# A change to a kernel

A Trainium2 kernel in raw Bass. Each change is traced through the code before it is run; then its result is given, and at the end why.

## The inputs

From the reference program:

~~~python
D_MODEL = 1024
BATCH = 1
SEQ = 512
DEPTH = 1
DEC_BATCH = 8
DEC_SEQ = 4
PAST_LEN = 1024
PAGE_SIZE = 128
HEAD_DIM = 64
N_Q_HEADS = 8
N_KV_HEADS = 2
Q_PER_KV = N_Q_HEADS // N_KV_HEADS
WINDOW = 128
ATTN_BLOCK = 128
ATTN_WIDTH = N_Q_HEADS * HEAD_DIM
KV_WIDTH = N_KV_HEADS * HEAD_DIM
CONV_WIDTH = D_MODEL // 4
CONV_K = 3
N_MEM = 256
N_MEM_HEADS = 4
MEM_WIDTH = N_MEM_HEADS * HEAD_DIM
MIX_WIDTH = ATTN_WIDTH + CONV_WIDTH + MEM_WIDTH
IN_WIDTH = ATTN_WIDTH + 2 * KV_WIDTH + 3 * CONV_WIDTH + MEM_WIDTH
N_EXPERTS = 32
TOP_K = 4
D_FF = D_MODEL
SWIGLU_LIMIT = 7.0
SWIGLU_ALPHA = 1.702
MOE_BLOCK = 128
EPS = 1e-5
ATTN_SCALE = HEAD_DIM ** -0.5
kernel_name = "hybrid_swa_shortconv_memxattn_moe_step"
_drawn_inputs = setup_inputs
def setup_inputs(seed: int = 0) -> dict:
    key = jax.random.key(seed)
    ks = jax.random.split(key, 24)
    f32 = jnp.float32
    win_len = min(WINDOW, PAST_LEN)
    def nrm(k, shape, scale):
        return jax.random.normal(k, shape, f32) * scale
    return {
        'x_prompt': nrm(ks[0], (BATCH, SEQ, D_MODEL), 1.0),
        'x_sample': nrm(ks[1], (DEC_BATCH, DEC_SEQ, D_MODEL), 1.0),
        'mem_prompt': nrm(ks[2], (BATCH, N_MEM, D_MODEL), 1.0),
        'cache_win_k': nrm(ks[3], (DEPTH, DEC_BATCH, win_len, N_KV_HEADS, HEAD_DIM), 1.0),
        'cache_win_v': nrm(ks[4], (DEPTH, DEC_BATCH, win_len, N_KV_HEADS, HEAD_DIM), 1.0),
        'state_conv': nrm(ks[5], (DEPTH, DEC_BATCH, CONV_K - 1, CONV_WIDTH), 1.0),
        'cache_mem_k': nrm(ks[6], (DEPTH, DEC_BATCH, N_MEM, N_MEM_HEADS, HEAD_DIM), 1.0),
        'cache_mem_v': nrm(ks[7], (DEPTH, DEC_BATCH, N_MEM, N_MEM_HEADS, HEAD_DIM), 1.0),
        'g_attn_norm': 1.0 + nrm(ks[8], (DEPTH, D_MODEL), 0.01),
        'w_in': nrm(ks[9], (DEPTH, D_MODEL, IN_WIDTH), D_MODEL ** -0.5),
        'conv_w': nrm(ks[10], (DEPTH, CONV_K, CONV_WIDTH), CONV_K ** -0.5),
        'attn_sinks': nrm(ks[11], (DEPTH, N_Q_HEADS), 0.5),
        'g_mem_norm': 1.0 + nrm(ks[12], (DEPTH, D_MODEL), 0.01),
        'w_mem_kv': nrm(ks[13], (DEPTH, D_MODEL, 2 * MEM_WIDTH), D_MODEL ** -0.5),
        'g_mix_out': 1.0 + nrm(ks[14], (DEPTH, MIX_WIDTH), 0.01),
        'w_out': nrm(ks[15], (DEPTH, MIX_WIDTH, D_MODEL), MIX_WIDTH ** -0.5),
        'g_ffn_norm': 1.0 + nrm(ks[16], (DEPTH, D_MODEL), 0.01),
        'w_router': nrm(ks[17], (DEPTH, D_MODEL, N_EXPERTS), D_MODEL ** -0.5),
        'b_router': nrm(ks[18], (DEPTH, N_EXPERTS), 0.01),
        'w_gate_up': nrm(ks[19], (DEPTH, N_EXPERTS, D_MODEL, 2 * D_FF), D_MODEL ** -0.5),
        'b_gate_up': nrm(ks[20], (DEPTH, N_EXPERTS, 2 * D_FF), 0.01),
        'w_down': nrm(ks[21], (DEPTH, N_EXPERTS, D_FF, D_MODEL), D_FF ** -0.5),
        'b_down': nrm(ks[22], (DEPTH, N_EXPERTS, D_MODEL), 0.01),
        'g_final': 1.0 + nrm(ks[23], (D_MODEL,), 0.01),
    }
def setup_inputs(seed=0):
    import zlib
    import numpy as np
    out = dict(_drawn_inputs(seed))
    spreads = {}
    factors = {'g_mem_norm': 2.885, 'b_gate_up': 8.0, 'b_down': 8.0, 'g_final': 5.795}
    for name, (base, spread) in spreads.items():
        noise = np.random.default_rng([zlib.crc32(name.encode()), seed]).standard_normal(out[name].shape)
        drawn = base * np.exp(spread * noise) if base else spread * noise
        out[name] = __import__('jax').numpy.asarray(drawn.astype(out[name].dtype))
    for name, factor in factors.items():
        out[name] = (out[name] * factor).astype(out[name].dtype)
    return out
~~~

## The kernel

This version passes the check below. Parts that the changes do not touch are left out, as marked.

~~~python
from contextlib import ExitStack
import numpy as np
import concourse.bass as bass
from concourse import mybir
F32 = mybir.dt.float32
F32R = mybir.dt.float32r
I32 = mybir.dt.int32
U32 = mybir.dt.uint32
ALU = mybir.AluOpType
ACT = mybir.ActivationFunctionType
AX = mybir.AxisListType
P = 128
D = 1024
KD = D // P
# ... lines 15 to 21 left out
NE, TOPK = 32, 4
# ... lines 23 to 28 left out
CAP = 104
EXTRA = 20
FROM_TABLE = 10
TOP_KEY = 32768
UB = 4
NCH = 6
CHW = 4096
HALVES = 2 * NCH
# ... lines 37 to 39 left out
assert NE % UB == 0 and EXTRA % UB == 0 and HALVES % HBUF == 0
BLOCKS = -(-NT // CAP)
assert EXTRA >= (NT * TOPK) // CAP
_C = {}
_n = 0
for _name, _w in (("ident", P), ("tri", P), ("ones", P), ("dist", 256), ("slot", CAP),
                  ("tokid", NTT), ("sel", 8), ("valid", NTT), ("iota", NE), ("blk", EXTRA),
                  ("mhalf", 16), ("limit", 1), ("alimit", 1), ("eye2", NE), ("sbias", 320)):
# ... lines 48 to 50 left out
def constants():
# ... lines 52 to 60 left out
    sb = np.zeros((P, 2, 160), np.float32)
    for r in range(2):
        for row in range(P):
# ... lines 64 to 66 left out
            sb[row, r, :WIN] = np.where(dc < WIN, -slope * dc / SCALE, BIG)
            for j in range(NSM):
                ok = j // TS == b and j % TS <= t
                sb[row, r, WIN + j] = -slope * (t - j % TS) / SCALE if ok else BIG
    put("sbias", sb.reshape(P, 320))
    put("slot", np.arange(CAP)[None, :])
    put("tokid", P * np.arange(NTT)[None, :] + p[:, None] - NT)
    put("sel", (p[:, None] // 4) % 8 == np.arange(8)[None, :])
    put("valid", np.arange(NTT)[None, :] * P + p[:, None] < NT)
    put("iota", np.arange(NE)[None, :])
    put("eye2", p[:, None] % NE == np.arange(NE)[None, :])
    put("blk", np.arange(EXTRA)[None, :])
# ... lines 79 to 82 left out
def build(nc, x_prompt, x_sample, mem_prompt, cache_win_k, cache_win_v, win_kT, mem_kT, cache_mem_v,
# ... lines 84 to 87 left out
    with ctx:
        const_dram = nc.inline_tensor(constants(), name="shape_constants")
        const_dram = const_dram.ap() if hasattr(const_dram, "ap") else const_dram
        hn_tbl = nc.dram_tensor("hn_tbl", (NT, D), F32, kind="Internal").ap()
# ... lines 92 to 97 stand in the diff
        sems = {}
        def sem(name):
            if name not in sems:
                sems[name] = ctx.enter_context(nc.semaphore(name))
            return sems[name]
# ... lines 103 to 106 left out
        low_b = [sb(f"low{q}", CHW, F32R) for q in range(NCH)]
        high_b = [sb(f"high{i}", HW, F32R) for i in range(HBUF)]
        with nc.sbuf_tensor("area", [P, 8192 + 13 * NT], F32) as area:
            pass
        area_r = sb("area_r", 8192 + 13 * NT, F32R)
# ... lines 112 to 118 stand in the diff
        us_t = sb("us", 2 * NB * 6)
        lg_t = sb("lg", NTT * (NE + TOPK))
        flag_i = sb("flag_i", 1, I32)
        eid_i = sb("eid_i", EXTRA + 1, I32)
        idx_i = sb("idx_i", UB, I32)
        row_i = sb("row_i", NTT, I32)
        def c_(name, rows=P):
            a, b = _C[name]
            return cst[0:rows, a:b]
        ident = c_("ident")
        limit, alimit = c_("limit"), c_("alimit")
# ... lines 130 to 139 left out
        wo = view(area, 0, [KD, D])
        zT = view(area, 8192, [13, NT])
        memT = view(area, 8192, [KD, NMEM])
        wm = view(ring, 0, [KD, 512])
# ... lines 144 to 149 left out
        xT0 = view(ring, 9280, [KD, NT])
# ... lines 151 to 159 left out
        wi = [view(ring, W_OFF + c * 2 * D, [KD, 256]) for c in range(7)]
# ... lines 161 to 166 left out
        hnT = view(ring, W_OFF + 6144, [2, KD, P])
# ... lines 168 to 174 left out
        def moe_buf(shape):
            v = view(area, a[0], shape)
            a[0] += int(np.prod(shape))
            return v
        xg = moe_buf([2, D])
        xH, xL, aH, aL = (view(area_r, a[0] + i * KD * CAP, [KD, CAP]) for i in range(4))
        a[0] += 4 * KD * CAP
        gt = moe_buf([2, 512])
        sg = moe_buf([2, 512])
        up = moe_buf([2, 512])
        yrow = moe_buf([2, D])
        hot = view(area_r, a[0], [2, NTT, CAP])
        a[0] += 2 * NTT * CAP
        NVC = NE + EXTRA + 2
# ... lines 189 to 194 left out
        posm = moe_buf([NTT, NVC])
        gate = moe_buf([NTT, NVC])
        rv = view(area_r, a[0], [2, NTT, 4])
        rv_all = view(area_r, a[0] + 2 * NTT * 4, [NVC, NTT, 4])
# ... lines 199 to 205 stand in the diff
        R_OFF = NCH * CHW + (HBUF - 1) * HW
        chosen = view(ring, R_OFF, [NTT, NE])
# ... lines 208 to 215 left out
        assert 2 * D + 3 * nbig - 512 + 12 * NTT * NE <= 2 * D + 4 * KD * CAP
# ... lines 217 to 222 left out
        wr = wr_t[:, :].rearrange("p (k e) -> p k e", k=KD)
# ... lines 224 to 245 left out
        banks = [psum[:, i * 512:(i + 1) * 512] for i in range(8)]
        def bias_bank(j, half):
            return banks[((4, 5) if j == 0 else (3, 7))[half]]
        def bias_row(j):
            return yrow[:, 1, :] if j == 1 else bias4
        def counted(n):
            return n if isinstance(n, int) and n < FROM_TABLE else n - (NE - FROM_TABLE)
        def wait(eng, name, value):
            if not isinstance(value, int) or value > 0:
                eng.wait_ge(sem(name), value)
# ... lines 256 to 267 left out
        PART_ORDER = (0, 2, 1)
# ... lines 269 to 276 left out
        RING = [("part", 0, 0), ("part", 0, 1), ("ss", 0, 0)] + [("part", 0, x) for x in range(2, 6)]
        for _j in range(1, NTT - 1):
            RING += [("ss", _j, 0)] + [("part", _j, x) for x in range(3)] + [("hT", _j - 1, 0), ("hT", _j - 1, 1), ("part", _j, 3),
                                                                          ("hT", _j - 1, 2), ("part", _j, 4), ("lg", _j - 1, 0), ("part", _j, 5)]
# ... lines 281 to 287 left out
        def ring_evicted(kind, j, x):
# ... lines 289 to 292 left out
            return {"part": ("h_part", 6 * j + x + 1), "ss": ("ss3_ready", j + 1), "hT": ("hT_ready", 3 * j + x + 1),
# ... lines 294 to 307 left out
        def raw_w(t, part=0, parts=1):
            n = HW // parts
            return view(raw_b[t // 2], (t % 2) * HW + part * n, [n])
        def low_w(t, part=0, parts=1):
            n = HW // parts
            return view(low_b[t // 2], (t % 2) * HW + part * n, [n])
        SEQ = [(0, t) for t in range(2, 10)] + [(1, 0), (1, 1), (0, 10), (0, 11)]
        SEQ_LAST = [(0, t) for t in range(2, 12)] + [(1, 0), (1, 1)]
        def half_at(i, last):
            if i < HALVES:
                return (SEQ_LAST if last else SEQ)[i]
            return SEQ[i - HALVES][0] + 1, SEQ[i - HALVES][1]
        def place(n, i):
            return n * HALVES + (2 + i)
# ... lines 322 to 324 left out
        def _(sp):
# ... lines 326 to 333 left out
            for c in range(7):
                sp.dma_start(wi[c], w_in[c].rearrange("p (k n) -> p k n", k=KD)).then_inc(sem(f"ld_wi{c}"), 16)
# ... lines 336 to 341 left out
            for m in range(2):
                sp.dma_start(o_mkp[0, 0, m * P:(m + 1) * P].rearrange("m h d -> m (h d)"),
                             mkv[:, m, 0:256]).then_inc(sem("st_out"), 16)
# ... lines 345 to 350 stand in the diff
            sp.dma_start(mckT, mem_kT).then_inc(sem("ld_mck"), 16)
            sp.wait_ge(sem("kvr_dve"), 3)
# ... lines 353 to 362 left out
            sp.dma_start(gffn, g_ffn.broadcast_to([P, D])).then_inc(sem("ld_gffn"), 16)
# ... lines 364 to 390 left out
            sp.wait_ge(sem("lg_pe"), NTT)
            sp.wait_ge(sem("sq_pe"), NTT)
# ... lines 393 to 398 stand in the diff
            flag = sp.value_load(flag_i[0:1, 0:1], min_val=0, max_val=1)
            def refill(q, expert, used):
                sp.wait_ge(sem("w_used"), used)
                load_chunk(expert, q)
# ... lines 403 to 408 stand in the diff
            for n in range(2 * UB):
                if n == 2 * UB - 1:
# ... lines 411 to 416 left out
            for n in range(NE - UB, NE - 2):
                refills(n)
# ... lines 419 to 424 stand in the diff
                    sp.dma_start(yf[0:ROWS[j], j, :], y_tbl[j * P:j * P + ROWS[j], :]).then_inc(sem(f"ld_y{j}"), 16)
            def store_rows(again):
# ... lines 427 to 432 left out
            sp.wait_ge(sem("w_used"), (NE - 1) * HALVES + 4)
            sp.dma_start(gfin, g_final.rearrange("(a n) -> a n", a=1).broadcast_to([P, D])).then_inc(sem("ld_gf"), 16)
# ... lines 435 to 437 left out
            with sp.If(flag > 0):
                sp.wait_ge(sem("st_y"), 16 * NTT)
                sp.wait_ge(sem("ld_yl"), 16)
# ... lines 441 to 446 stand in the diff
                        n = it * UB + (NE + u)
                        e = sp.value_load(eid_i[0:1, bass.ds(it * UB + u, 1)], min_val=0, max_val=NE - 1)
                        refill(3, e, n * HALVES - 4)
                        refill(4, e, n * HALVES - 2)
                        f = sp.value_load(eid_i[0:1, bass.ds(it * UB + (u + 1), 1)], min_val=0, max_val=NE - 1)
# ... lines 452 to 457 stand in the diff
                for q in range(2):
                    sp.wait_ge(sem(f"chunk{q}"), 16 * (NE + EXTRA + 1))
                sp.dma_start(gfin, g_final.rearrange("(a n) -> a n", a=1).broadcast_to([P, D])).then_inc(sem("ld_gf"), 16)
                sp.wait_ge(sem("scattered"), (NE + EXTRA - 1) * 16)
# ... lines 462 to 465 left out
        def _(pool):
            pool.wait_ge(sem("ld_cst"), 16)
# ... lines 468 to 474 stand in the diff
                pool.wait_ge(sem("ms_ready"), r + 1)
                nc.gpsimd.tensor_tensor(rs7[0:n, r:r + 1], ms7[0:n, r:r + 1], mh[0:n, 0:1], ALU.pow).then_inc(sem("rs_ready"), 1)
            def normalise(i):
                kind, n, nh, w = UNITS[i]
                s, m = s_view(i), nh // HALF_UNITS[i]
                for part in range(HALF_UNITS[i]):
                    a_ = 8 * (i % 2) + part * m
                    pool.wait_ge(sem("rinv_ready"), HB[i] + part + 1)
                    ri = rinv[:, a_:a_ + m].rearrange("p (h o) -> p h o", o=1).broadcast_to([P, m, w])
                    nc.gpsimd.tensor_tensor(s[:, part * m:(part + 1) * m, :], s[:, part * m:(part + 1) * m, :], ri, ALU.mult).then_inc(sem("p_ready"), 1)
# ... lines 485 to 500 left out
            for j in range(1, NTT):
# ... lines 502 to 506 left out
                if j == 1:
                    pool.wait_ge(sem("conv_done"), 2)
# ... lines 509 to 519 stand in the diff
            nc.gpsimd.memset(xg, 0.0).then_inc(sem("zeroed"), 1)
            pool.wait_ge(sem("zeroed"), 2)
            pool.wait_ge(sem("tables_ready"), 1)
            def slots(n, k):
# ... lines 524 to 535 stand in the diff
            pool.wait_ge(sem("eid_zero"), 1)
            none = pool.value_load(eid_i[0:1, EXTRA:EXTRA + 1], min_val=0, max_val=0)
            def table_rows(first, last):
# ... lines 539 to 541 left out
                for i in range(first, last):
                    n = ROWS[i // TOPK]
                    nc.gpsimd.indirect_dma_start(
                        slot_tbl[:, :], bass.IndirectOffsetOnAxis(ap=slot_i[0:n, i:i + 1].bitcast(U32), axis=0),
                        slot_row[0:n, i, :], None, bounds_check=bound, oob_is_err=False).then_inc(sem("table"), 16)
            def table_slots(n, k):
                pool.wait_ge(sem("ld_cst"), 32)
                nc.gpsimd.tensor_copy(idx_i[0:CAP, k % UB:k % UB + 1], slot_sb[0:CAP, bass.ds(n, 1), 0])
                nc.gpsimd.tensor_copy(gcol[0:CAP, k % UB:k % UB + 1], slot_sb[0:CAP, bass.ds(n, 1), 1]).then_inc(sem("rv_ready"), 1)
                pool.wait_ge(sem("rv_ready"), n)
            def gather(n, k, table=False):
# ... lines 553 to 555 left out
                nc.gpsimd.indirect_dma_start(
                    xg[0:CAP, k % 2, :], None, hn_tbl[:, :],
                    bass.IndirectOffsetOnAxis(ap=idx_i[0:CAP, k % UB:k % UB + 1].bitcast(U32), axis=0),
                    bounds_check=bound, oob_is_err=False).then_inc(sem("gathered"), 16)
            def scatter(n, k):
                pool.wait_ge(sem("yrow_ready"), n * 2)
                if isinstance(n, int) and 0 < n <= 3:
                    for j in ((0, 1) if n == 1 else (n,)):
                        pool.wait_ge(sem(f"bias_added{j}"), 16)
                wait(pool, "scattered", n * 16 - 16)
                pool.reg_add(bound, none, NT - 1)
                nc.gpsimd.indirect_dma_start(
                    y_tbl[:, :], bass.IndirectOffsetOnAxis(ap=idx_i[0:CAP, (k - 1) % UB:(k - 1) % UB + 1].bitcast(U32), axis=0),
                    yrow[0:CAP, (k - 1) % 2, :], None,
                    bounds_check=bound, oob_is_err=False, compute_op=ALU.add).then_inc(sem("scattered"), 16)
            def head(m):
                if m:
# ... lines 573 to 579 stand in the diff
                if old:
# ... lines 581 to 588 stand in the diff
                if table:
                    table_slots(n + 2, k + 2)
                if old or table:
                    gather(n + 2, k + 2, table)
                if old and isinstance(n, int) and 2 <= n < 7:
# ... lines 594 to 601 left out
            def add_bias(j):
                pool.wait_ge(sem("bias_row"), 2 * j + 2)
                pool.reg_add(bound, none, NT - 1)
                nc.gpsimd.indirect_dma_start(
                    y_tbl[:, :], bass.IndirectOffsetOnAxis(ap=row_i[0:ROWS[j], j:j + 1].bitcast(U32), axis=0),
                    bias_row(j)[0:ROWS[j], :], None,
# ... lines 608 to 618 left out
            last_slots = bass.IndirectOffsetOnAxis(ap=idx_i[0:CAP, UB - 1:UB].bitcast(U32), axis=0)
# ... lines 620 to 642 left out
            with pool.Else():
                head(NE)
                with pool.Fori(0, EXTRA // UB) as it:
                    for u in range(UB):
                        period(it * UB + (NE + u), u)
                rows_last(NE + EXTRA, 2)
                last_store(2)
        @block.scalar
        def _(ac):
            ac.dma_start(cst[:, :], const_dram[:, 0:_C["sbias"][0]]).then_inc(sem("ld_cst"), 16)
            ac.dma_start(vecs[:, :], vectors).then_inc(sem("ld_vec"), 16)
            for r in range(7):
                ap, n = row_tile(r)
                ac.wait_ge(sem(f"ld_mem{r}" if r < 2 else f"ld_x{r - 2}"), 16)
                wait(ac, "ss_ready", r)
                nc.scalar.activation(junk[0:n], ap, ACT.Square, accum_out=ss7[0:n, r:r + 1]).then_inc(sem("ss_ready"), 1)
            ac.dma_start(sink[:, 0:8], attn_sinks[0:1, :].broadcast_to([P, 8])).then_inc(sem("ld_sm"), 16)
            ac.dma_start(brt[:, :], b_router[0:1, :].broadcast_to([P, NE])).then_inc(sem("ld_sm"), 16)
# ... lines 661 to 679 left out
            def softmax_exp(i, part=0):
                kind, n, nh, w = UNITS[i]
                s, par, m = s_view(i), 8 * (i % 2), nh // HALF_UNITS[i]
                if part == 0:
# ... lines 684 to 736 left out
            def mix_squares(j):
# ... lines 738 to 741 left out
                wait(ac, "sq_sums", j)
# ... lines 743 to 753 left out
            def h_square(j):
                n = ROWS[j]
                ac.wait_ge(sem("h_part"), 6 * (j + 1) if j < 4 else 26)
                wait(ac, f"st_hn{j % 2}", 16 * (j // 2))
# ... lines 758 to 764 left out
            ac.wait_ge(sem("pad_rows"), 1)
            nc.scalar.copy(bias_r[0:2 * NE, :], bias_raw[0:2 * NE])
            nc.scalar.copy(bias_r[2 * NE:3 * NE, 2 * D:3 * D], bias_raw[2 * NE:3 * NE, 2 * D:3 * D]).then_inc(sem("bias_high"), 1)
# ... lines 768 to 848 left out
            def high_part(n, i, last=False):
                d, t = half_at(i, last)
                ac.wait_ge(sem(f"chunk{t // 2}"), n * 16 + 16 * (d + 1))
                wait(ac, "w_used", place(n, i) - (HBUF - 1))
                nc.scalar.copy(high_w(i), raw_w(t)).then_inc(sem("w_high"), 1)
            def y_rows(n, k, used):
                ac.wait_ge(sem("w_used"), used)
                if isinstance(n, int) and n == 2:
                    ac.wait_ge(sem("bias_added1"), 16)
                wait(ac, "scattered", n * 16 - 32)
                wait(ac, "rv_ready", n - 1)
# ... lines 860 to 862 left out
            def gate_over(n, fh):
                ac.wait_ge(sem("w_used"), n * HALVES + 4 * fh + 4)
                nc.scalar.activation(gt[0:CAP, fh, :], banks[2 * fh][0:CAP, :], ACT.Relu, bias=limit[0:CAP], scale=-1.0).then_inc(sem("over_ready"), 1)
            def gate_sigmoid(n, fh):
                wait(ac, "glu_ready", n * 2 + (fh - 1))
# ... lines 868 to 872 left out
            def x_high(n):
                for half in range(2):
                    ac.wait_ge(sem("xg_pe"), n * 2 + (half + 1))
                    nc.scalar.copy(xH[:, 4 * half:4 * half + 4, :], split(banks[half][:, 0:4 * CAP], 4)).then_inc(sem("x_high"), 1)
# ... lines 877 to 887 left out
            def row_squares(j, times):
                n = ROWS[j]
                ac.wait_ge(sem(f"ld_y{j}"), 16 * times)
                wait(ac, "ssf_raw", 7 * (times - 1) + ROW_ORDER.index(j))
# ... lines 892 to 902 left out
                                         accum_out=ssl[0:CAP, half:half + 1]).then_inc(sem("ssl_raw"), 1)
            def period(n, k, last=False):
# ... lines 905 to 910 stand in the diff
                    if i == 6:
                        gate_over(n, 1)
                        if not last:
                            x_high(n + 1)
# ... lines 915 to 922 stand in the diff
                        row_squares(3, 1)
                        row_squares(4, 1)
# ... lines 925 to 941 left out
            for c, part in enumerate((2, 3, 2)):
                last = nc.scalar.copy(gate3[:, :, c * NE:(c + 1) * NE], rv_all[:, 0:NE, :, part].rearrange("p e j -> p j e"))
            last.then_inc(sem("gate3_ready"), 1)
            def bias_evict(j):
                n = ROWS[j]
                if j >= 2:
                    ac.wait_ge(sem(f"bias_added{0 if j == 2 else j - 1}"), 16)
                for half in range(2):
                    ac.wait_ge(sem("bias_pe"), 2 * j + half + 1)
                    nc.scalar.copy(bias_row(j)[0:n, half * 512:(half + 1) * 512],
                                   bias_bank(j, half)[0:n, :]).then_inc(sem("bias_row"), 1)
# ... lines 953 to 967 left out
            with ac.Else():
                ac.wait_ge(sem("w_used"), NE * HALVES)
                head(NE)
                with ac.Fori(0, EXTRA // UB) as it:
# ... lines 972 to 982 left out
        def _(dv):
            chain = [0]
            def link(ins):
                chain[0] += 1
                ins.then_inc(sem("dve_chain"), 1)
                dv.wait_ge(sem("dve_chain"), chain[0])
# ... lines 989 to 1002 left out
            def rows_T(r):
                n = row_tile(r)[1]
                for half in range(2):
# ... lines 1006 to 1008 left out
                    g = vec((G_MEM if r < 2 else G_ATTN) + half * 4, 4).broadcast_to([P, 4, n])
# ... lines 1010 to 1054 left out
            def denominators(i, part=0):
# ... lines 1056 to 1058 left out
                dv.wait_ge(sem("exp_ready"), HB[i] + part + 1)
# ... lines 1060 to 1104 left out
            def square_sums(j):
                n, par = ROWS[j], j % 2
                dv.wait_ge(sem("sq_ready"), j + 1)
                wait(dv, "sq_pe", j - 1)
                v.tensor_reduce(sqs[:, par, 0, 0:n], sq[:, 0:4, 0:n].rearrange("p t n -> p n t"), AX.X, ALU.add)
                v.tensor_reduce(sqs[:, par, 1:3, 0:n], sq[:, 4:8, 0:n].rearrange("p (c t) n -> p c n t", c=2), AX.X, ALU.add).then_inc(sem("sq_sums"), 1)
# ... lines 1111 to 1121 left out
            def h_parts(j, xs):
                n, par = ROWS[j], j % 2
                if xs[0] == 0:
                    dv.wait_ge(sem("rs3_ready"), j + 1)
                    dv.wait_ge(sem(f"ld_xr{par}"), 16 * (j // 2 + 1))
                    wait(dv, f"st_h{par}", 16 * (j // 2))
                for x in xs:
                    part = PART_ORDER[x % 3]
                    cols = slice((x // 3) * 512, (x // 3 + 1) * 512)
                    dv.wait_ge(sem("h_pe"), j * 6 + x + 1)
                    wait(dv, "h_part", j * 6 + x)
# ... lines 1133 to 1162 left out
            def choose(j):
# ... lines 1164 to 1170 left out
                v.tensor_tensor(lm[0:n, j, :], lg[0:n, j, 0:NE], top[0:n, j, TOPK:TOPK + 1].broadcast_to([n, NE]), ALU.subtract).then_inc(sem("lgm_ready"), 1)
# ... lines 1172 to 1198 left out
            link(v.tensor_tensor(selt, sink[:, 0:8], c_("sel"), ALU.mult))
            v.tensor_tensor(wr, wr, vec(G_FFN, KD).broadcast_to([P, KD, NE]), ALU.mult).then_inc(sem("wo_ready"), 1)
# ... lines 1201 to 1206 left out
            v.memset(eid_i[:, EXTRA:EXTRA + 1], 0).then_inc(sem("eid_zero"), 1)
# ... lines 1208 to 1309 left out
            def hot_slots(n, k):
                wait(dv, "info_pe", counted(n) - 1)
                v.tensor_tensor(hot[:, k % 2], c_("slot").rearrange("p (o s) -> p o s", o=1).broadcast_to([P, NTT, CAP]),
                                posm[:, :, bass.ds(n, 1)].broadcast_to([P, NTT, CAP]), ALU.is_equal).then_inc(sem("hot_ready"), 1)
            def slot_info(n, k, again=True):
                dv.wait_ge(sem("info_pe"), counted(n) + 1)
                wait(dv, "scattered", n * 16 - 48)
# ... lines 1317 to 1319 left out
                v.tensor_reduce(gcol[0:CAP, k % UB:k % UB + 1], info[:, 2:4], AX.X, ALU.add).then_inc(sem("gcol_ready"), 1)
            def table_keys():
                link(v.tensor_scalar(key_base[:, :], c_("iota"), -1.0, float(TOP_KEY), ALU.mult, ALU.add))
                base = key_base[:, :].rearrange("p (o e) -> p o e", o=1).broadcast_to([P, NTT, NE])
# ... lines 1324 to 1330 left out
            def table_gates(k):
                link(v.tensor_tensor(key_hit, slot_key, key_top[:, :, k:k + 1].broadcast_to([P, NTT, NE]), ALU.is_equal))
                link(v.tensor_tensor(key_hit, key_hit, gate[:, :, 0:NE], ALU.mult))
                rows = slot_row.rearrange("p (j k) c -> p j k c", j=NTT)
                link(v.tensor_reduce(rows[:, :, k, 1], key_hit, AX.X, ALU.add))
                last = v.tensor_scalar(rows[:, :, k, 0], c_("tokid"), float(NT), None, ALU.add)
# ... lines 1337 to 1345 left out
            link(v.tensor_reduce(wk[:, 9, 0:1], cnt, AX.X, ALU.max))
# ... lines 1347 to 1349 left out
            with dv.If(flag > 0):
# ... lines 1351 to 1363 left out
                sel, tmp, shf = (b[:, 0:EXTRA * NE].rearrange("p (i e) -> p i e", e=NE) for b in (big1, big2, big3))
                for i in range(EXTRA):
                    bi = c_("blk")[:, i:i + 1]
                    link(v.tensor_scalar(tmp[:, i, :], inc, bi, None, ALU.is_gt))
                    link(v.tensor_scalar(sel[:, i, :], cx, bi, None, ALU.is_le))
                    link(v.tensor_scalar(shf[:, i, :], cx, bi, float(-CAP), ALU.subtract, ALU.mult))
                link(v.tensor_tensor(sel, sel, tmp, ALU.mult))
                link(v.tensor_scalar(shf, shf, float(CAP), None, ALU.add))
                one = wk[:, 7, 0:EXTRA]
                link(v.tensor_reduce(one, sel, AX.X, ALU.add))
                link(v.tensor_scalar(one, one, -1.0, None, ALU.add))
                for j in range(NTT):
                    pj, gj = posm[:, j, NE:NE + EXTRA], gate[:, j, NE:NE + EXTRA]
                    pe_ = posm[:, j:j + 1, 0:NE].broadcast_to([P, EXTRA, NE])
                    link(v.tensor_tensor(tmp, pe_, shf, ALU.subtract))
                    link(v.tensor_tensor(tmp, tmp, sel, ALU.mult))
                    link(v.tensor_reduce(pj, tmp, AX.X, ALU.add))
                    link(v.tensor_tensor(pj, pj, one, ALU.add))
                    link(v.tensor_tensor(tmp, gate[:, j:j + 1, 0:NE].broadcast_to([P, EXTRA, NE]), sel, ALU.mult))
                    link(v.tensor_reduce(gj, tmp, AX.X, ALU.add))
                for i in range(EXTRA):
# ... lines 1385 to 1392 stand in the diff
                v.memset(eid_i[:, 0:EXTRA], 0).then_inc(sem("dve_chain"), skipped)
            dv.wait_ge(sem("dve_chain"), chain[0])
            v.memset(mx, 0.0).then_inc(sem("route_ready"), 1)
            def x_low(n):
                for half in range(2):
                    hs = slice(half * 4, half * 4 + 4)
                    dv.wait_ge(sem("x_high"), n * 2 + (half + 1))
                    v.tensor_tensor(xL[:, hs, :], split(banks[half][:, 0:4 * CAP], 4), xH[:, hs, :], ALU.subtract).then_inc(sem("x_low"), 1)
# ... lines 1401 to 1404 left out
            def clip_up(n, fh):
                dv.wait_ge(sem("w_used"), n * HALVES + 4 * fh + 4)
                wait(dv, "act_pe", n * 2 + (fh - 1))
                v.tensor_scalar(up[0:CAP, fh, :], banks[2 * fh + 1][0:CAP, :], LIMIT, -LIMIT, ALU.min, ALU.max).then_inc(sem("up_ready"), 1)
            def swiglu(n, fh):
# ... lines 1410 to 1412 left out
                v.scalar_tensor_tensor(out=g, in0=banks[2 * fh][0:CAP, :], scalar=LIMIT, in1=g, op0=ALU.min, op1=ALU.mult).then_inc(sem("glu_made"), 1)
                dv.wait_ge(sem("glu_made"), m + 1)
# ... lines 1415 to 1452 left out
            def last_rows(times):
                dv.wait_ge(sem("ld_yl"), 16 * times)
                dv.wait_ge(sem("w_used"), NE * HALVES + (times - 1) * (EXTRA * HALVES + 2))
# ... lines 1456 to 1467 left out
            def period(n, k, last=False, table=False, bare=False):
                old = not (last or table or bare)
                for i in range(10 if last else HALVES):
# ... lines 1471 to 1487 left out
                    if isinstance(n, int) and n == 0 and i == 4:
                        table_keys()
                    if isinstance(n, int) and n == 0 and i == 8:
                        table_tops()
                    if isinstance(n, int) and n == 1 and i in (1, 4, 7, 10):
# ... lines 1493 to 1514 left out
            with dv.Else():
                dv.wait_ge(sem("w_used"), NE * HALVES)
# ... lines 1517 to 1520 left out
                dv.wait_ge(sem("gathered"), (NE + EXTRA + 2) * 16)
# ... lines 1522 to 1529 left out
        def _(pe):
            mm, tr = nc.tensor.matmul, nc.tensor.transpose
# ... lines 1532 to 1537 left out
            def rows_T(r):
# ... lines 1539 to 1544 left out
                for half in range(2):
                    for k in range(4):
                        kk = half * 4 + k
# ... lines 1548 to 1573 left out
            def z_half(t, half):
# ... lines 1575 to 1577 left out
                wait(pe, "z_act" if half else "z_dve", i)
# ... lines 1579 to 1722 left out
            def part(j, x):
# ... lines 1724 to 1749 left out
            def group_sums():
                for half in range(2):
                    bank = ring("sum", NTT - 1, half)
                    pe.wait_ge(sem("group_out"), half + 1)
                    mm(bank[0:NSM, :], c_("eye2"), hrow[:, 0, half * 512:(half + 1) * 512], start=True, stop=True).then_inc(sem("sum_pe"), 1)
            def router_rows(j):
                n, par = ROWS[j], j % 2
                pe.wait_ge(sem("h_part"), 6 * (j + 1) if j < NTT - 1 else 6 * j + 2)
                for half in range(2):
                    bank = ring("hT", j, half)
                    for k in range(4):
                        kk = half * 4 + k
# ... lines 1762 to 1771 left out
            def router_sums(j):
# ... lines 1773 to 1775 left out
                mm(bank[0:n, 0:NE], lgT[:, j % 2, 0:n], c_("eye2"), start=True, stop=True).then_inc(sem("lg_pe"), 1)
# ... lines 1777 to 1845 left out
            pe.wait_ge(sem("wo_ready"), 1 + KD)
            pe.wait_ge(sem("exp_ready"), HB[8])
            part(0, 0)
# ... lines 1849 to 1851 left out
            part(0, 1)
# ... lines 1853 to 1857 left out
            part(0, 2)
            probs_T(9, (0, 1))
            part(0, 3)
            values(9)
            part(0, 4)
            part(0, 5)
            square_sums(1)
            for x in range(3):
                part(1, x)
            router_rows(0)
            part(1, 3)
            router(0)
            part(1, 4)
            router_sums(0)
            part(1, 5)
            for j in range(2, NTT - 1):
                pe.wait_ge(sem("job_out"), JB[MEM_UNIT + min(j, 3) + 1])
                square_sums(j)
                for x in range(3):
                    part(j, x)
                places(j - 2)
                router_rows(j - 1)
                part(j, 3)
                router(j - 1)
                part(j, 4)
                router_sums(j - 1)
                part(j, 5)
# ... lines 1885 to 1899 left out
            def info(n, k):
                pe.wait_ge(sem("hot_ready"), counted(n) + 1)
                pe.wait_ge(sem("rv_ready"), n)
                wait(pe, "gcol_ready", counted(n))
                for j in range(NTT):
                    last = mm(banks[6][0:CAP, 416:420], hot[:, k % 2, j, :], rv[:, k % 2, j, :], start=(j == 0), stop=(j == NTT - 1))
                last.then_inc(sem("info_pe"), 1)
            def x_rows(n, k):
                pe.wait_ge(sem("gathered"), n * 16 + 16)
                wait(pe, "glu_made", n * 2 - 1)
                for half in range(2):
                    for q in range(4):
                        kk = half * 4 + q
                        last = tr(banks[half][:, q * CAP:(q + 1) * CAP], xg[0:CAP, k % 2, kk * P:(kk + 1) * P], ident[0:CAP, 0:CAP])
                    last.then_inc(sem("xg_pe"), 1)
            def act_rows(n, fh, overflow=False):
# ... lines 1916 to 1918 left out
                elif fh == 0:
                    pe.wait_ge(sem("gcol_ready"), min(n + 2, FROM_TABLE) if isinstance(n, int) else FROM_TABLE)
                for q in range(4):
                    last = tr(banks[6 + fh][:, q * CAP:(q + 1) * CAP], up[0:CAP, fh, q * P:(q + 1) * P], ident[0:CAP, 0:CAP])
                last.then_inc(sem("act_pe"), 1)
            def products(bank, high, low, wh, wl, stop, start=False):
# ... lines 1925 to 1943 stand in the diff
                f0 = (t - 8) * 2
                if f0 % 4 == 0:
                    pe.wait_ge(sem("act_low"), n * 2 + (f0 // 4 + 1))
                pe.wait_ge(sem("w_low"), place(n, i) + 1)
                wh, wl = split(high_w(i), 2), split(low_w(t), 2)
                for c in range(2):
                    for dh in range(2):
                        cols = slice(dh * 512, (dh + 1) * 512)
                        ins = products(banks[4 + dh][0:CAP, :], aH[:, f0 + c, :], aL[:, f0 + c, :], wh[:, c, cols], wl[:, c, cols],
                                       f0 + c == KD - 1, f0 + c == 0)
                    if c == 0 and middle:
                        act_rows(n, 1)
                ins.then_inc(sem("w_used"), 1)
# ... lines 1957 to 1961 left out
            def bias_term(j):
                n = ROWS[j]
                pe.wait_ge(sem("gate3T_ready"), 1)
                for half in range(2):
                    mm(bias_bank(j, half)[0:n, :], gate3T[:, j, 0:n], bias_r[:, 2 * D + half * 512:2 * D + (half + 1) * 512],
                       start=True, stop=True).then_inc(sem("bias_pe"), 1)
            def head(m):
                if m:
                    info(m, 0)
                x_rows(m, 0)
# ... lines 1972 to 1978 stand in the diff
            def period(n, k, last=False, table=False, bare=False, overflow=False):
                early = n if isinstance(n, int) and n < UB else None
                if early == 0:
                    bias_term(0)
# ... lines 1983 to 1994 stand in the diff
                if not last:
                    x_rows(n + 1, k + 1)
                wait(pe, "yrow_ready", n * 2)
                down(n, 6, last)
# ... lines 1999 to 2005 stand in the diff
                    if not (table or bare):
                        info(n + 2, k)
                down(n, 8 if last else 10, last)
                down(n, 9 if last else 11, last)
            pe.wait_ge(sem("pad_rows"), 2)
            pe.wait_ge(sem("hot_ready"), 1)
            for j in range(NTT):
                last = mm(banks[6][0:CAP, 416:418], hot[:, 0, j, :], rv_all[:, 0, j, 0:2], start=(j == 0), stop=(j == NTT - 1))
# ... lines 2014 to 2017 left out
            for j in range(NTT):
                last = mm(banks[6][0:CAP, 416:420], hot[:, 0, j, :], rv_all[:, 0, j, :], start=(j == 0), stop=(j == NTT - 1))
# ... lines 2020 to 2031 left out
            with pe.If(flag > 0):
                head(NE)
                with pe.Fori(0, EXTRA // UB) as it:
# ... lines 2035 to 2038 left out
def laid_out(x):
# ... lines 2040 to 2042 left out
    return {
# ... lines 2044 to 2051 left out
        "w_in": np.concatenate([heads(w_in.T[:512]).T, w_in[:, 512:]], axis=1)[:, W_COLS].reshape(KD, P, 7, 256).transpose(2, 1, 0, 3).reshape(7, P, KD * 256),
# ... lines 2053 to 2055 left out
        "w_gate_up": x["w_gate_up"].reshape(NE, KD, P, 2, 512, 2).transpose(0, 3, 5, 2, 1, 4).reshape(NE * 4, P, CHW),
# ... lines 2057 to 2063 left out
def kernel(**inputs):
# ... lines 2065 to 2068 left out
    for name, a in laid_out({k: np.asarray(v) for k, v in inputs.items()}).items():
        a = np.ascontiguousarray(a)
        arrays[f"in_{name}"] = a
        args.append(nc.dram_tensor(f"in_{name}", a.shape, mybir.dt.from_np(a.dtype), kind="ExternalInput").ap())
    for i, shape in enumerate(_OUTS):
        args.append(nc.dram_tensor(f"out_{i}", shape, F32, kind="ExternalOutput").ap())
# ... lines 2075 to 2078 left out
~~~

## The check

Each version is built for the chip and then run in the instruction-level simulator with its race detector on. The run must end, and the outputs must be finite and agree with the reference within bounds. A version can fail by a data race, a semaphore race, a deadlock, NaN or inf, wrong values, a read of memory that it has not written, or a refusal by the build. The simulator fills memory that was never written with NaN and refuses most reads of bytes that still belong to an earlier tile.

## Change 1, to the kernel above

~~~diff
--- before.py
+++ after.py
@@ -92,6 +92,7 @@
         y_tbl = nc.dram_tensor("y_tbl", (NT, D), F32, kind="Internal").ap()
         empty_slots = nc.inline_tensor(np.tile(np.array([NT, 0], np.float32), (CAP * NE, 1)), name="empty_slots")
         empty_slots = empty_slots.ap() if hasattr(empty_slots, "ap") else empty_slots
+        bias_tbl = nc.dram_tensor("bias_tbl", (NE, 2, 4, 512), F32, kind="Internal").ap()
         slot_tbl = nc.dram_tensor("slot_tbl", (CAP * NE, 2), F32, kind="Internal").ap()
         def sb(name, w, dt=F32):
             return ctx.enter_context(nc.sbuf_tensor(name, [P, w], dt))
@@ -112,7 +113,7 @@
         cst = sb("cst", _C["sbias"][0])
         vecs = sb("vecs", 70)
         bias_r = sb("bias_r", 3 * D, F32R)
-        pick_r = sb("pick_r", 2 * CAP, F32R)
+        ones_r = sb("ones_r", CAP, F32R)
         wr_t = sb("wr", KD * NE)
         brt = sb("brt", NE)
         small = sb("small", 200)
@@ -199,7 +200,6 @@
         a[0] += (2 + NVC) * NTT * 4
         gcol = moe_buf([UB])
         cnt = moe_buf([NE])
-        ptab = moe_buf([NVC])
         nbig = max(NTT * TOPK, EXTRA) * NE
         big1, big2, big3 = (view(area, 2 * D + i * nbig, [nbig]) for i in range(3))
         wk = view(area, 2 * D + 3 * nbig - 512, [12, NTT * NE])
@@ -345,6 +345,8 @@
                 sp.dma_start(o_mvp[0, 0, m * P:(m + 1) * P].rearrange("m h d -> m (h d)"),
                              mkv[:, m, 256:512]).then_inc(sem("st_out"), 16)
             sp.wait_ge(sem("bias_low"), 1)
+            for part in range(2):
+                sp.dma_start(bias_tbl[:, part], bias_r[part * NE:(part + 1) * NE, 0:2 * D].bitcast(F32).rearrange("p (q w) -> p q w", q=4)).then_inc(sem("bias_io"), 16)
             sp.dma_start(kcT, win_kT).then_inc(sem("ld_kc"), 16)
             sp.dma_start(vc, cache_win_v[0].rearrange("b s h d -> s b (h d)")).then_inc(sem("ld_kc"), 16)
             sp.wait_ge(sem("z_pe"), 8)
@@ -393,6 +395,11 @@
             for par, n in ((0, 3), (1, 2)):
                 sp.wait_ge(sem(f"st_h{par}"), 16 * n)
                 sp.wait_ge(sem(f"st_hn{par}"), 16 * n)
+            def load_bias(expert):
+                for g in range(4):
+                    sp.dma_start(bias_r[32 * g:32 * g + 2, 0:512].bitcast(F32), bias_tbl[expert, :, g]).then_inc(sem("bias_io"), 16)
+            sp.wait_ge(sem("bias_io"), 32)
+            load_bias(0)
             sp.wait_ge(sem("gathered"), 16)
             load_chunk(0, 5)
             sp.wait_ge(sem("route_ready"), 1)
@@ -403,6 +410,8 @@
             def refills(n):
                 for q in (1, 2, 3, 4):
                     refill(q, n + 1, n * HALVES + (2 * q + 2))
+                    if q == 1:
+                        load_bias(n + 1)
                 refill(0, n + 2, n * HALVES + HALVES)
                 refill(5, n + 1, n * HALVES + HALVES + 2)
             refill(0, 1, 2)
@@ -419,6 +428,8 @@
             n = NE - 2
             for q in (1, 2, 3, 4):
                 refill(q, n + 1, n * HALVES + (2 * q + 2))
+                if q == 1:
+                    load_bias(n + 1)
             refill(5, n + 1, n * HALVES + HALVES + 2)
             def load_rows():
                 for j in ROW_ORDER:
@@ -441,6 +452,7 @@
                 e = sp.value_load(eid_i[0:1, 0:1], min_val=0, max_val=NE - 1)
                 refill(0, e, n * HALVES + HALVES)
                 refill(1, e, (NE - 1) * HALVES + 4)
+                load_bias(e)
                 refill(2, e, (NE - 1) * HALVES + 6)
                 with sp.Fori(0, EXTRA // UB) as it:
                     for u in range(UB):
@@ -452,6 +464,7 @@
                         refill(0, f, n * HALVES + 2)
                         refill(5, e, n * HALVES + 2)
                         refill(1, f, n * HALVES + 4)
+                        load_bias(f)
                         refill(2, f, n * HALVES + 6)
                 sp.wait_ge(sem("w_used"), (NE + EXTRA) * HALVES + 2)
                 sp.wait_ge(sem("w_low"), (NE + EXTRA) * HALVES + 4)
@@ -468,7 +481,7 @@
             mh = c_("mhalf")
             nc.gpsimd.memset(bias_r[2 * NE:P, :].bitcast(F32), 0.0).then_inc(sem("pad_rows"), 1)
             pool.wait_ge(sem("pad_rows"), 1)
-            nc.gpsimd.memset(pick_r[2 * NE:P, :].bitcast(F32), 0.0).then_inc(sem("pad_rows"), 1)
+            nc.gpsimd.memset(ones_r[:, :].bitcast(F32), 1.0).then_inc(sem("pad_rows"), 1)
             pool.wait_ge(sem("pad_rows"), 2)
             for r in range(7):
                 n = row_tile(r)[1]
@@ -509,11 +522,9 @@
                     pool.wait_ge(sem("ul_ready"), 1)
                     nc.gpsimd.memset(rv_all.bitcast(F32), 0.0).then_inc(sem("rv_clear"), 1)
                     nc.gpsimd.memset(posm, -1.0)
-                    nc.gpsimd.memset(gate, 0.0)
-                    nc.gpsimd.memset(ptab, 0.0).then_inc(sem("rv_clear"), 1)
+                    nc.gpsimd.memset(gate, 0.0).then_inc(sem("rv_clear"), 1)
                 elif j == 2:
                     pool.wait_ge(sem("rv_clear"), 2)
-                    nc.gpsimd.tensor_copy(ptab[:, 0:NE], c_("eye2"))
                     nc.gpsimd.tensor_copy(rv_all[:, :, :, 0], c_("tokid").rearrange("p (o j) -> p o j", o=1).broadcast_to([P, NVC, NTT])).then_inc(sem("tables_ready"), 1)
             pool.wait_ge(sem("group_pe"), 2)
             nc.gpsimd.memset(gate3, 0.0).then_inc(sem("zeroed"), 1)
@@ -524,12 +535,6 @@
                 wait(pool, "info_pe", counted(n) - 1)
                 nc.gpsimd.tensor_copy(rv[:, k % 2], rv_all[:, bass.ds(n, 1)].rearrange("p o j c -> p (o j) c")).then_inc(sem("rv_ready"), 1)
                 pool.wait_ge(sem("rv_ready"), n)
-            def pick_rows(n, k):
-                wait(pool, "w_used", (n - 2) * HALVES + 9)
-                nc.gpsimd.tensor_copy(pick_r[0:2 * NE, (k % 2) * CAP:(k % 2 + 1) * CAP],
-                                      ptab[0:2 * NE, bass.ds(n, 1)].broadcast_to([2 * NE, CAP])).then_inc(sem("pick_ready"), 1)
-                pool.wait_ge(sem("pick_ready"), n + 1)
-            pick_rows(0, 0)
             for par, n in ((0, 3), (1, 2)):
                 pool.wait_ge(sem(f"st_hn{par}"), 16 * n)
             bound = pool.alloc_register("bound")
@@ -573,7 +578,6 @@
                     slots(m, 0)
                     gather(m, 0)
                 slots(m + 1, 1)
-                pick_rows(m + 1, 1)
                 gather(m + 1, 1)
             def period(n, k, last=False, table=False, bare=False):
                 old = not (last or table or bare)
@@ -581,8 +585,6 @@
                     slots(n + 2, k)
                 if not isinstance(n, int) or n > 0:
                     scatter(n, k)
-                if not last:
-                    pick_rows(n + 2, k)
                 if isinstance(n, int) and 0 < n < UB:
                     pool.wait_ge(sem("scattered"), n * 16)
                     add_bias(n + 1)
@@ -905,6 +907,9 @@
                 for i in range(10 if last else HALVES):
                     if i == 0 and (not isinstance(n, int) or n > 0):
                         y_rows(n, k, n * HALVES + 2)
+                    if i == 0 and isinstance(n, int) and n < UB:
+                        for j in range(n + (n > 0), n + 2):
+                            bias_evict(j)
                     if i == 2:
                         gate_over(n, 0)
                         gate_sigmoid(n, 0)
@@ -915,8 +920,6 @@
                         gate_sigmoid(n, 1)
                     if not last or i + 3 < 10:
                         high_part(n, i + 3, last)
-                    if isinstance(n, int) and n < UB and (i == 1 or i == 0 == n):
-                        bias_evict(n + i)
                     if last and i == 5:
                         row_squares(2, 1)
                     if last and i == 6:
@@ -1385,8 +1388,6 @@
                     link(v.tensor_tensor(tmp[:, i, :], sel[:, i, :], c_("iota"), ALU.mult))
                 link(v.tensor_reduce(one, tmp, AX.X, ALU.add))
                 link(v.tensor_copy(eid_i[:, 0:EXTRA], one))
-                link(v.tensor_tensor(tmp, sel, c_("eye2").rearrange("p (o e) -> p o e", o=1).broadcast_to([P, EXTRA, NE]), ALU.mult))
-                link(v.tensor_reduce(ptab[:, NE:NE + EXTRA], tmp, AX.X, ALU.add))
                 link(gate_parts(P, 0, NTT, NE, NE + EXTRA))
                 skipped = chain[0] - c0
             with dv.Else():
@@ -1925,19 +1926,22 @@
                 mm(bank, high, wh, start=start, stop=False)
                 mm(bank, low, wh, start=False, stop=False)
                 return mm(bank, high, wl, start=False, stop=stop)
-            def pick(k):
-                return pick_r[:, (k % 2) * CAP:(k % 2 + 1) * CAP]
+            def biases_in(n):
+                wait(pe, "glu_made", n * 2)
+                pe.wait_ge(sem("bias_io"), n * 64 + 96)
+                for g in range(4):
+                    mm(banks[g][0:CAP, :], ones_r[32 * g:32 * g + 2, :], bias_r[32 * g:32 * g + 2, 0:512], start=(g >= 2), stop=(g == 0))
             def gate_up(n, i, last, k):
                 t = half_at(i, last)[1]
                 q = t // 2
                 bank = banks[q][0:CAP, :]
-                if t % 2 == 0:
-                    mm(bank, pick(k), bias_r[:, q * 512:(q + 1) * 512], start=True, stop=False)
                 pe.wait_ge(sem("w_low"), place(n, i) + 1)
                 wh, wl = split(high_w(i), 4), split(low_w(t), 4)
                 for c in range(4):
                     kk = (t % 2) * 4 + c
-                    ins = products(bank, xH[:, kk, :], xL[:, kk, :], wh[:, c, :], wl[:, c, :], kk == KD - 1)
+                    if t == 3 and c == 3:
+                        biases_in(n)
+                    ins = products(bank, xH[:, kk, :], xL[:, kk, :], wh[:, c, :], wl[:, c, :], kk == KD - 1 and q > 0, kk == 0 and q < 2)
                 ins.then_inc(sem("w_used"), 1)
             def down(n, i, last, middle=None):
                 t = half_at(i, last)[1]
@@ -1972,7 +1976,6 @@
                 if not m:
                     gate_rows()
                 pe.wait_ge(sem("x_low"), m * 2 + 2)
-                pe.wait_ge(sem("pick_ready"), m + 1)
                 gate_up(m - 1, 10, True, 0)
                 gate_up(m - 1, 11, True, 0)
                 info(m + 1, 1)
@@ -1983,12 +1986,11 @@
                 if early is not None:
                     bias_term(early + 1)
                 gate_up(n, 0, last, k)
+                if early is not None:
+                    pe.wait_ge(sem("bias_row"), 2 * early + 4)
                 gate_up(n, 1, last, k)
-                wait(pe, "glu_made", n * 2)
                 gate_up(n, 2, last, k)
                 gate_up(n, 3, last, k)
-                if early is not None:
-                    pe.wait_ge(sem("bias_row"), 2 * early + 4)
                 gate_up(n, 4, last, k)
                 act_rows(n, 0, overflow)
                 gate_up(n, 5, last, k)
@@ -1999,7 +2001,6 @@
                 down(n, 7, last, middle=last)
                 if not last:
                     pe.wait_ge(sem("x_low"), n * 2 + 4)
-                    pe.wait_ge(sem("pick_ready"), n + 2)
                     gate_up(n, 8, last, k + 1)
                     act_rows(n, 1)
                     gate_up(n, 9, last, k + 1)
~~~

### Trace

1. The diff in order.
 - New DRAM table `bias_tbl` (32, 2, 4, 512).
 - `pick_r` (208 words) becomes `ones_r` (104 words). `ptab` (54 words) leaves the area.
 - SP stores `bias_r[0:64, 0:2D]` to `bias_tbl` with `bias_io`, waits for 32, then `load_bias` fills rows 32g and 32g+1, columns 0:512. Calls sit after each `refill(1, ...)`, in the normal and overflow paths.
 - Pool fills `ones_r`, and drops the `ptab` writes, `pick_rows` and `pick_ready`.
 - ACT moves `bias_evict` to the front of i == 0.
 - DVE drops two `ptab` instructions in the overflow branch.
 - PE replaces the one-hot matmuls by `biases_in` inside half t = 3, with new start/stop flags. The `glu_made` and `bias_row` waits move earlier, and the `pick_ready` waits go.

2. Table contents. The store follows `sp.wait_ge(sem("bias_low"), 1)`. The lines producing `bias_low` are left out. The old `ptab[0:2 * NE]`, a copy of `eye2`, summed rows e and 32+e, so both parts lie in those 64 rows. Part 0 writes [32, 4, 512] from rows 0:32, part 1 from rows 32:64. `bias_tbl[expert, :, g]` is [2, 512], columns g*512 onward, the slice once used for bank g. Two rows times ones give high plus low, the old sum. Both DMA sides are F32, so there is no cast on this SP queue, and the last dimension is contiguous.

3. Does `load_bias(0)` overwrite rows still being stored? Stores add 16 each and SP waits for 32, the full count, before the load. That also orders the DRAM write before the read, as the Trainium skill's DMA page demands. Rows 64:128 were set by Pool's memset. ACT waits `pad_rows` 1 before making the high part, and the DMA comes much later. `bias_term` reads columns 2D:3D, disjoint from 0:512. No conflict there.

4. Semaphore counts. `biases_in(n)` waits n*64 + 96: 96 for n = 0, which is 32 plus four loads; 160 for n = 1; 2080 for n = 31; 3360 for n = 51. The normal path loads experts 0 to 31 (n+1 for n = 0..30). The overflow path loads `e` once, then `f` for u; the last `f` reads `eid_i[EXTRA]`, held at 0. Can two sets be in flight, so that a count mixes them? `load_bias(n + 1)` follows `refill(1, n + 1, n*12 + 4)`. With head giving 2, w_used n*12+4 is reached by half i = 1 (t = 3), whose last product follows `biases_in(n)` on PE, and that had waited for set n in full. So one set is in flight at a time, and the old bytes have been read before they are replaced. The Trainium skill states that matmuls complete in program order.

5. Accumulation flags. Bank 0: t = 0, kk = 0 starts it (q < 2); kk = 7 has stop False since q = 0; the g = 0 bias stops it. Bank 1: t = 2 starts it; the bias adds with start False before c == 3; the last product stops it. Banks 2 and 3: the bias starts them, t = 4 and t = 6 have start False, kk = 7 stops. M = 104 touches all four quadrants, so start clears the whole bank. `gate_over(n, 0)` and `clip_up(n, 0)` wait n*12 + 4, after the bias in banks 0 and 1. `fh` = 1 waits n*12 + 8, after t = 7. All sums are complete when read.

6. Operand legality. `ones_r[32g:32g+2, :]` and the moving rows both start at 0/32/64/96, the row positions that the Trainium skill's TensorE page permits. The four row tiles target four different banks, so they cannot meet in one. The products around them use every row group and cannot overlap a bias tile. `ones_r` is filled on all 128 rows with `pad_rows` reaching 2, and PE waits `pad_rows` 2 before its head.

7. Banks 2 and 3 are now written at t = 3 instead of t = 4 and t = 6. Who may still read them? For the previous expert: `gate_over` and `swiglu` on bank 2 and `clip_up` on bank 3. `biases_in` first waits `glu_made` n*2, and DVE issues `clip_up` before the instruction of `swiglu` that increments `glu_made`. Bank 3 is also `bias_bank(j, 0)` for j ≥ 1; the wait `bias_row` 2*early + 4 now stands before `gate_up(n, 1, ...)`, where `biases_in` runs. For n = 0 that is 4, j = 0 and 1 evicted; for n = 3 it is 10, all five. Bank 3 is protected.

8. Does the earlier `bias_row` wait make a cycle? ACT at i = 0 evicts j = 0, 1 for n = 0, then j = 2, 3, 4: the old set. For n = 2, `bias_evict(3)` waits `bias_added2`. Pool issues `add_bias(2)` in its period 1 after `scatter(1)`, which needs `yrow_ready` 2 (start of ACT period 1), and after `bias_row` 6 (also ACT period 1). For n = 3, `bias_added3` likewise comes from Pool's period 2. `bias_term` precedes `gate_up(n, 0)` on PE. Every edge goes to an earlier point, and the first halves' weights were converted before ACT entered the period. The issuing lines of `add_bias(0)` and `add_bias(1)` are left out, but `scatter(1)` requires both, so they precede it on Pool. No cycle appears.

9. The dropped `pick_rows` also held Pool at w_used n*12 + 9 in period n. What did that shelter? `gather(n + 2)` overwrites `xg[n % 2]`, read by `x_rows(n)` in PE period n-1. `scatter(n)` waits `yrow_ready` 2n, whose `y_rows(n)` waits w_used n*12 + 2, after that read. `idx_i` and `gcol` slot n-2 served scatter n-1, which `scatter(n)` awaits through `scattered` n*16 - 16. At n = 0 no scatter runs; the gather needs the index made from `info(2)`, issued after `x_rows(0)` and `x_rows(1)`. The gather's own waits are left out, yet no gather can use an index not made. In head(NE) the same chain through `info(NE + 1)` serves.

10. Remaining edits. `rv_clear` still totals 2, its second increment now on the `gate` memset, which comes after `posm` on Pool. `skipped` is computed from `chain[0] - c0`, so both branches still agree. No printed use of `ptab`, `pick` or `pick_r` survives, and SBUF use shrinks.

11. Forecast. The riskiest new access is the DMA rewrite of `bias_r[32g:32g+2, 0:512]` while PE uses it; `refill(1, ...)` with w_used n*12 + 4 closes it, and `bias_io` n*64 + 96 closes the read. The early writes of banks 2 and 3 are closed by the `glu_made` and moved `bias_row` waits. What remains is doubt over builder treatment of two-row tiles at partition 96 and over unprinted lines; a pass is expected.

Verdict before the run: it passes the check (chance of passing: 80 in 100).

### Result

The version failed with a semaphore race.

~~~text
SemaphoreRace: PE (I-11850) waits for semaphore $147 gathered >= 160, which can be met by Pool (I-1493) (incremented it to 160) and also by Pool (I-1532) (incremented it to 176): on hardware the wait may pass after either.
~~~

## Trying a fix

The waiter is `x_rows(9)`: `n * 16 + 16` is 160. Pool's increments to 160 and 176 are `gather(9)` and `gather(10)`. `FROM_TABLE` is 10, so the index of `gather(10)` comes from `table_slots`, which waits for no `info_pe`; earlier gathers got theirs from `info(n + 2)`, issued after `x_rows(n + 1)`. The deleted `pick_rows(n + 2, k)` waited `w_used` n * 12 + 9, reached by `down(n, 6)`, after `x_rows(n + 1)`. Without it `gather(10)` follows neither PE's wait nor the end of `gather(9)`. A repair can restore that order in every table period. The other printed gathers keep the `info` chain, likely through the gather's left-out wait, and bare periods gather nothing. Placing it before `table_slots` also keeps its old place before the slot copies.

~~~diff
--- before.py
+++ after.py
@@ -590,4 +590,5 @@
                     add_bias(n + 1)
                 if table:
+                    wait(pool, "w_used", n * HALVES + 9)
                     table_slots(n + 2, k + 2)
                 if old or table:
~~~

In period 8 Pool now waits for `w_used` 105, which PE reaches only after `x_rows(9)` has passed its wait for 160, so the increment to 176 is ordered after it. The same holds in each table period. PE needs only `gather(n + 1)` and `scatter(n - 1)` by then, both issued earlier, so no cycle arises. The kernel before had this wait. The remaining risk is another shelter lost with `pick_rows` in old or bare periods, or a later fault in the bias path. Chance of passing: 87 in 100.

The patched version passed the check.

The run confirms that the race on `gathered` is gone and that no other fault shows in the check; the patched version was not run on a chip. One detail of the try needs correcting: by `w_used` n * 12 + 9 PE needs only `scatter(n - 2)`, since `y_rows(n)` waits for `scattered` at n * 16 - 32; that is issued earlier too, so there is still no cycle. The calls that set `table` and the gather's own waits are left out; that period 8 is a table period is read from `FROM_TABLE`, and that no left-out wait ordered `gather(10)` is read from the message. The patch cures the fault and keeps the whole bias change. It gives up the overlap of a table gather with PE's `down(n, 6)`. A wait for `xg_pe` at n * 2 + 4, the end of `x_rows(n + 1)`, would also order the gathers and hold Pool less (not run).

## Why change 1 failed

The rule here is that a DMA increment which a wait for DMA increments did not count must be ordered after that wait, or after the increments which it counted. For a shared DMA semaphore this comes from the Trainium skill's DMA page: two DMAs in flight on one semaphore can satisfy the wait before the first has landed. Before the change the wait inside `pick_rows` supplied the order. A chip could be harmed, with `xg` read stale (not run).

The trace in hindsight. Step 9 went wrong. It found the dropped hold, "w_used n*12 + 9 in period n", and asked what it sheltered, but tested only buffers: `xg`, `idx_i` and `gcol`. It never asked who waits on `gathered` while the next gather is issued. It used "no gather can use an index not made" for n = 0 and the same chain for head(NE); both lean on `info`, and no table period was checked. PE issues no `info` for a table expert because of `if not (table or bare)`.

The evidence was printed: `x_rows` waits for `n * 16 + 16`, `gather` adds 16 to the same `gathered`, and Pool's remaining printed hold on PE in period 8, `scatter(8)`, rests through `y_rows(8)` on `w_used` 98, which falls before `x_rows(9)`. Step 4 applied exactly this test to `bias_io`, asking whether two sets could be in flight, and its counts hold; the test was not repeated for the semaphore that the removed wait had guarded. Step 11's riskiest access was the wrong place.

To carry over. When a removed block carries a wait, list every later DMA on that queue with a shared semaphore, and check on each path (here computed index and table) that a transfer which a consumer's wait does not count is issued either after that wait has passed or after the transfers which it counts have completed.
